# A change to a kernel

A Trainium2 kernel in Tile. Each change is traced through the code before it is run; then its result is given, and at the end why.

## The inputs

From the reference program:

~~~python
D_MODEL = 1024
BATCH = 1
SEQ = 256
DEPTH = 2
N_EVEN = (DEPTH + 1) // 2
N_ODD = DEPTH // 2
DN_ALPHA = (2.0 * DEPTH) ** 0.25
DN_BETA = (8.0 * DEPTH) ** -0.25
LN_EPS = 1e-5
NEG = -1e30
Q_BLOCK = 128
GM_WIDTH = D_MODEL // 2
GM_GROUPS = 4
GM_GROUP_DIM = GM_WIDTH // GM_GROUPS
GM_CHUNK = 128
MLA_HEADS = 8
MLA_NOPE = 64
MLA_ROPE = 32
MLA_V = 64
MLA_Q_RANK = D_MODEL // 4
MLA_KV_RANK = D_MODEL // 8
ROPE_BASE = 10000.0
AB_IN = 2 * GM_WIDTH + MLA_Q_RANK + MLA_KV_RANK + MLA_ROPE
AB_MIX = GM_WIDTH + MLA_HEADS * MLA_V
AB_SPLITS = (GM_WIDTH, 2 * GM_WIDTH, 2 * GM_WIDTH + MLA_Q_RANK,
             2 * GM_WIDTH + MLA_Q_RANK + MLA_KV_RANK)
NSA_HEADS = 16
NSA_GROUPS = 2
NSA_HPG = NSA_HEADS // NSA_GROUPS
NSA_DH = 64
NSA_CMP_LEN = 32
NSA_CMP_STRIDE = 16
NSA_CMP_HIDDEN = 256
NSA_SEL_LEN = 64
NSA_TOPK = 8
NSA_SEL_QBLOCK = 64
NSA_WINDOW = 512
NSA_BRANCHES = 3
NSA_KV = NSA_GROUPS * NSA_DH
C_MIX = NSA_HEADS * NSA_DH
NSA_FORCE = 1e4
MOE_GROUPS = 4
~~~

The reference program's inputs, by name, type and shape:

~~~text
x: float32 [1, 256, 1024]
positions: int32 [1, 256]
ab_w_in: float32 [1, 1024, 1440]
ab_gm_ln_g: float32 [1, 512]
ab_gm_ln_b: float32 [1, 512]
ab_gm_ws: float32 [1, 4, 128, 128]
ab_gm_bs: float32 [1, 4, 128]
ab_mla_q_norm: float32 [1, 256]
ab_mla_kv_norm: float32 [1, 128]
ab_mla_w_uq: float32 [1, 256, 768]
ab_mla_w_uk: float32 [1, 128, 512]
ab_mla_w_uv: float32 [1, 128, 512]
ab_w_o: float32 [1, 1024, 1024]
c_w_in: float32 [1, 1024, 1840]
c_cmp_pos: float32 [1, 2, 32, 64]
c_w_ck1: float32 [1, 2048, 256]
c_w_ck2: float32 [1, 256, 64]
c_w_cv1: float32 [1, 2048, 256]
c_w_cv2: float32 [1, 256, 64]
c_gate_b: float32 [1, 48]
c_w_o: float32 [1, 1024, 1024]
moe_w_rg: float32 [2, 1024, 4]
moe_b_rg: float32 [2, 4]
moe_w_re: float32 [2, 1024, 32]
moe_b_re: float32 [2, 32]
moe_w_gate: float32 [2, 32, 1024, 256]
moe_w_up: float32 [2, 32, 1024, 256]
moe_w_down: float32 [2, 32, 256, 1024]
ln1_g: float32 [2, 1024]
ln1_b: float32 [2, 1024]
ln2_g: float32 [2, 1024]
ln2_b: float32 [2, 1024]
~~~

## The kernel

This version passes the check below. Parts that the changes do not touch are left out, as marked.

~~~python
import math
from contextlib import ExitStack
from functools import partial
import numpy as np
import concourse.bass as bass
import concourse.tile as tile
from concourse import mybir
from concourse.masks import make_identity
F32 = mybir.dt.float32
F32R = mybir.dt.float32r
BF16 = mybir.dt.bfloat16
I32 = mybir.dt.int32
AF = mybir.ActivationFunctionType
ALU = mybir.AluOpType
AX = mybir.AxisListType.X
PSUM = bass.MemoryType.PSUM
SEQ, D = 256, 1024
ALPHA = float(4.0 ** 0.25)
EPS = 1e-5
NEG = -1e30
KC = D // 128
HEADS0, NOPE, ROPE = 8, 64, 32
SCALE0 = float((NOPE + ROPE) ** -0.5)
SCALE1 = 0.125
NBLK = 15
GELU_A = math.sqrt(0.044715)
GELU_B = math.sqrt(2.0 / math.pi)
NQ = 8
NR = 40
RING = 21
BUFS = (4, 4)
SM = (14, 5)
# ... lines 33 to 38 stand in the diff
         + [(f"WO{i}", 2048) for i in range(4)],
         [("KVC", 2048), ("NAT0", 1216), ("NAT1", 1472), ("KSW", 2048), ("CK0", 2048), ("CK1", 2048), ("CV0", 2048),
          ("CV1", 2048)] + [(f"Q{i}", 2048) for i in range(4)] + [(f"WO{i}", 2048) for i in range(4)])
ORDER = ("A0 P xTl P P A1 P V0 V1 U0 P U1 P xTh yTh P X P qT UQ UKV Z kT Y SG WO1 P yTl P P M M M WO3 P WO2 M  "
         "M M WO0 M M M P M M M P M P M P M M",
         "NAT1 P P NAT0 P KSW xTl xTh P P KVC P Q0 P P X Z P QA Y Q1 P P P CK0 CK1 CV1 CV0 Q2 P P QB Q3 M P M  "
         "M WO0 P M P M M WO2 M M P WO1 M WO3 M M P M M P M M M M M")
WARM = (4, 0)
W1 = (7, 0)
AUTO = (6, 7)
PV = (1,)
WP = ()
POOL = ((1, 3), (9, 10))
PLAN = dict(p=[-4.8, 1.9, 5.2, 7.3, 10.0, 15.9, 18.9, 24.2, 28.5, 36.3, 40.5, 46.0], spl=2.6, pq=0.65,
            nat=8.5, blk=[6.0, 15.5], cmp=[15.1, 17.1], key=10.2,
            net=[20.0, 20.4, 22.1, 22.5, 24.6, 25.1, 26.5], qe=2.4,
            cm=[[29.1, 30.3, 31.3, 32.3], [54.8, 55.7, 55.8, 58.4]],
            b=[22.2, 28.0, 35.7, 43.1, 50.6, 57.9, 63.5, 73.7], s=[-1.7, 0.0, 1.5], hi=1.1, ex=1.1, we=2.3,
# ... lines 57 to 64 stand in the diff
    c = np.zeros((128, C_END), np.float32)
    p = np.arange(128)
    c[:, C_IOTA:C_IOTA + 65] = np.arange(65)
    c[:, C_THR:C_THR + 7] = 32.0 * np.arange(1, 8)
    for m in range(30):
        c[:, C_SEL + m] = (p % 32) == m
    for t in range(2):
        for n in range(NBLK):
# ... lines 73 to 78 stand in the diff
    c[:, C_FRQ] = np.tile(freq, 8)
    for r in (0, 64):
        c[r:r + 32, C_FRQ + 1] = 0.25
        c[r:r + 32, C_FRQ + 2] = math.pi / 2
        c[r:r + 64, C_FRQ + 3] = 1.0
        c[r + 32:r + 48, C_FRQ + 3] = -1.0
    mask = np.where(p[:, None] >= p[None, :], 0.0, NEG)
    return c, np.concatenate([p[:, None] < p[None, :], mask], 1).astype(np.float32)
class Ring:
    def __init__(self, pool, nc, size):
        self.pool, self.nc = pool, nc
        self.items, self.tiles, self.at = [], {}, 0
        self.places = list(range(size))
    def add(self, key, src=None, cols=2048, dtype=F32):
        self.items.append((key, src, cols, dtype))
    def pump(self, upto=None):
        while self.at < len(self.items) and self.places and (upto is None or self.at < upto):
            key, src, cols, dtype = self.items[self.at]
            place = self.places.pop(0)
            t = self.pool.tile([128, 2048], dtype, name=f"ring{self.at}", tag=f"ring{place}", bufs=1)
# ... lines 99 to 104 left out
    def renew(self, key, dtype):
        place = self.tiles[key][1]
        self.renewed = getattr(self, "renewed", 0) + 1
        t = self.pool.tile([128, 2048], dtype, name=f"renewed{self.renewed}", tag=f"ring{place}", bufs=1)
        self.tiles[key] = (t, place)
    def free(self, *keys):
        self.places += [self.tiles[key][1] for key in keys]
        self.pump()
def trunk(ctx, tc, a, out):
    nc = tc.nc
    consts = ctx.enter_context(tc.tile_pool(name="consts", bufs=1))
    ringp = ctx.enter_context(tc.tile_pool(name="ring", bufs=1))
    work = ctx.enter_context(tc.tile_pool(name="work", bufs=1))
    psum = ctx.enter_context(tc.tile_pool(name="psum", bufs=1, space=PSUM))
    V, S, G, T = nc.vector, nc.scalar, nc.gpsimd, nc.tensor
    cnt = [0]
    def nm(p):
        cnt[0] += 1
        return f"{p}_{cnt[0]}"
    def w4(dt=F32):
        return work.tile([128, 1024], dt, name=nm("w4"), tag="w4", bufs=2)
    def p2(dt=F32):
        return work.tile([128, 512], dt, name=nm("p2"), tag="p2", bufs=BUFS[0])
# ... lines 128 to 131 left out
    def sm(n):
        size = 18 if n <= 18 else 64
        return work.tile([128, size], F32, name=nm("sm"), tag=f"s{size}", bufs={18: SM[0], 64: SM[1]}[size])[:, :n]
    def k1(dt=F32):
        return work.tile([128, 256], dt, name=nm("k1"), tag="k1", bufs=BUFS[1])
    def ps(tag):
        bufs = {"A": 2, "S": 2, "T": 2, "O": 1, "C": 1}[tag]
        return psum.tile([128, 512], F32, name=nm("ps" + tag), tag=tag, bufs=bufs)
    def mm(o, lhsT, rhs, start, stop):
        T.matmul(o, lhsT, rhs, start=start, stop=stop, skip_group_check=True)
    x = consts.tile([128, 2, D], F32, name="x")
    cst = consts.tile([128, C_END], F32, name="cst")
    tri = k1()
    posi = k1(I32)[:, 0:128]
# ... lines 146 to 150 left out
    ring = Ring(ringp, nc, RING)
    m0, m1, moe = a["m0"], a["m1"], a["moe"]
    pairs = [0, 0]
    def add(layer, names):
        slots = {n: (i, c) for i, (n, c) in enumerate(SLOTS[layer])}
        pre = 0
        for e in names.split():
# ... lines 158 to 165 left out
            elif e in slots:
                i, c = slots[e]
# ... lines 168 to 170 left out
        add_moe(layer, pre, 12 * len(QUADS[layer]))
        ring.add(("R", layer))
    def add_moe(l, lo, hi):
        for i in range(lo, hi):
            q = QUADS[l][i // 12]
            ring.add((l, q, i % 12), moe[l, q, i % 12])
    for l in range(2):
        add(l, ORDER[l])
    def load_router(l):
        wr[0] = work.tile([128, KC, NR], F32, name=f"wr{l}", tag="wr", bufs=1)
        nc.sync.dma_start(wr[0], a["wr"][l].rearrange("p (k n) -> p k n", k=KC))
    def first_loads():
# ... lines 183 to 189 left out
        dma(cst, a["cst"])
# ... lines 191 to 197 left out
    ident = consts.tile([128, 128], F32, name="ident")
# ... lines 199 to 207 left out
    def first_constants():
        make_identity(nc, ident)
        V.tensor_copy(idb, ident)
    def more_constants():
# ... lines 212 to 216 left out
        V.tensor_scalar(aident, ident, ALPHA, None, op0=ALU.mult)
        V.tensor_copy(maskb, tri[:, 128:256])
        V.tensor_copy(trib, tri[:, 0:128])
    def bcast_rows(o, row, n):
        for i in range(n):
            mm(o[:, i * 128:(i + 1) * 128], ident[:, row + i:row + i + 1].to_broadcast([128, 128]), vec, i == 0, True)
    def rsqrt(v, eps, scale=None):
        n = v.shape[-1]
        t, r = sm(n), sm(n)
        if scale is None:
            V.tensor_scalar(t, v, eps, None, op0=ALU.add)
        else:
            V.tensor_scalar(t, v, scale, eps, op0=ALU.mult, op1=ALU.add)
        G.tensor_tensor(r, t, mhalf[:, :n], op=ALU.pow)
        return r
    HALF = [slice(0, 512), slice(512, 1024)]
    turns = [0]
    def split(src, n, small=False, sub=None):
        if small:
            w = []
            turns[0] += 1
            for h in range(n // 512):
                w.append([quarter(small - 1, turns[0] % 2 * 2 + i) for i in range(2)] if h else (p2(F32R), p2(F32R)))
                evac_split(*w[h], src[:, HALF[h]])
# ... lines 241 to 244 left out
        S.activation(hi, src, AF.Copy)
        (sub or V).tensor_tensor(lo, src, hi.bitcast(F32), op=ALU.subtract)
        return key, (hi, lo)
    def evac_split(hi, lo, src):
        S.activation(hi, src, AF.Copy)
        V.tensor_tensor(lo, src, hi.bitcast(F32), op=ALU.subtract)
# ... lines 251 to 254 left out
    def transpose_x(h, l, t, f):
        p = ps("T")
        for i in range(4):
            k = 4 * f + i
            T.transpose(p[:, i * 128:(i + 1) * 128], x[:, t, k * 128:(k + 1) * 128], ident)
        sl = (slice(None), slice(4 * f, 4 * f + 4), slice(t * 128, (t + 1) * 128))
        p = p.rearrange("p (k n) -> p k n", k=4)
        S.activation(h[sl], p, AF.Copy)
        return lambda: V.tensor_tensor(l[sl], p, h[sl].bitcast(F32), op=ALU.subtract)
    def warm(n, tag="T"):
        if n == 0:
            return
        p = ps(tag)
# ... lines 268 to 272 left out
    class Fill:
# ... lines 274 to 283 left out
        def rest(self):
# ... lines 285 to 287 left out
    class Splits:
# ... lines 289 to 294 left out
        def ahead(self):
            if self.at < len(self.parts):
                key, c0, n, last = self.parts[self.at]
                self.ready.append(split(ring.get(key)[:, c0:c0 + n], n, self.layer + 1 if self.at in self.small else 0, G if self.at in self.pool else V))
                if last:
                    ring.free(key)
# ... lines 301 to 306 left out
        def done(self):
            key = self.out.pop(0)
            if key is not None:
                ring.free(key)
    def gelu2(o, src, n, shape=None):
        b, c = p2()[:, :n], p2()[:, :n]
        S.activation(b, src, AF.Square, scale=GELU_A)
        V.scalar_tensor_tensor(c, b, 1.0, src, op0=ALU.add, op1=ALU.mult)
        S.activation(b, c, AF.Tanh, scale=GELU_B)
# ... lines 316 to 319 left out
    def stats(src, st=None):
        if st is None:
            st = sm(12).rearrange("p (h s) -> p h s", h=2)
            for h in range(2):
                V.bn_stats(st[:, h], src[h])
        mv = sm(2)
        V.bn_aggr(mv, st)
        return mv[:, 0:1], rsqrt(mv[:, 1:2], EPS)
    def gain_bias(l):
        o = ring.get(("R", l))
        for i in range(4):
            p = ps("T")
            bcast_rows(p, 32 * l + 16 + 4 * i, 4)
            S.activation(o[:, 512 * i:512 * i + 512], p, AF.Copy)
        return o[:, 0:1024], o[:, 1024:2048]
    def router_prep(l):
        w = wr[0]
        g, b = [col[:, P_LN + 16 * l + 8 * j:P_LN + 16 * l + 8 * j + 8, None].to_broadcast([128, KC, NR]) for j in range(2)]
        t = p2()
        wb, sums = t[:, 0:KC * NR].rearrange("p (k n) -> p k n", k=KC), t[:, KC * NR:(KC + 2) * NR]
        G.tensor_tensor(wb, w, b, op=ALU.mult)
        G.tensor_tensor(w, w, g, op=ALU.mult)
        for i, v in enumerate((wb, w)):
            V.tensor_reduce(sums[:, i * NR:(i + 1) * NR], v.rearrange("p k n -> p n k"), axis=AX, op=ALU.add)
        p = ps("C")
        mm(p[:, 0:2 * NR], oneh.to_broadcast([128, 128]), sums, True, False)
        mm(p[:, 0:NR], ident[:, V_RB + l:V_RB + l + 1].to_broadcast([128, 128]), vec[:, 0:NR], False, True)
        r = work.tile([128, 2, NR], F32, name=nm("rb"), tag="rb", bufs=2)
# ... lines 348 to 354 left out
    def project(l):
        acc = [[ps("A"), ps("A")], [ps("S"), ps("S")]]
        ks = WO_ORDER[l]
        ws = Splits([((f"WO{k // 2}", l), k % 2 * 1024, 1024, k ^ 1 in ks[:j]) for j, k in enumerate(ks)], 1, SMALL, layer=l)
        ys = [y_parts(l, k) for k in range(KC)]
        held = []
        def products(t, i):
            k = ks[i]
            if i == 0:
                for h in range(2):
                    mm(acc[t][h], aident, x[:, t, HALF[h]], True, False)
            y = [part[:, t * 128:(t + 1) * 128] for part in ys[k]]
            for h in range(2):
                w = held[i][h] if i in SMALL else [part[:, HALF[h]] for part in held[i]]
                mm3(acc[t][h], y, w, False, i == KC - 1)
# ... lines 370 to 376 left out
        return acc, step, products
    def close_mixer(l, rb, acc, step, products):
        nn, nm_ = [], []
        def raw(t):
            for h in range(2):
                S.activation(x[:, t, HALF[h]], acc[t][h], AF.Copy)
            return x[:, t], *stats(acc[t])
        def affine(h, of):
            p = ps("T")
            bcast_rows(p, 32 * l + 8 * of + 4 * h, 4)
            for t in range(2):
                xs = x[:, t, HALF[h]]
                V.tensor_tensor(xs, xs, p, op=(ALU.mult, ALU.add)[of])
        affines = [partial(affine, h, of) for h in range(2) for of in range(2)]
        def normalise(t):
            n, mean, r = nn[t]
            nmr = sm(1)
            V.scalar_tensor_tensor(nmr, mean, -1.0, r, op0=ALU.mult, op1=ALU.mult)
            nm_.append(nmr)
            for h in range(2):
                S.activation(n[:, HALF[h]], n[:, HALF[h]], AF.Identity, bias=nmr, scale=r)
        def scaled(t, o):
            r, nmr = nn[t][2], nm_[t]
            lb, lg = sm(NR), sm(NR)
# ... lines 401 to 403 left out
        for j in range(AUTO[l], KC):
# ... lines 405 to 408 left out
        products(1, KC - LAG)
        o0 = logits(l, xt)
        for i in range(KC - LAG + 1, KC):
            products(1, i)
        ring.free(*[(k, l) for k in (("yTh", "yTl"), ("QA", "QB"))[l]], ("X", l))
        w32 = work.tile([128, 2, 32], F32, name=nm("w32"), tag="w32", bufs=1)
        lg0 = scaled(0, o0)
        nn.append(raw(1))
        acc2 = [[ps("A"), ps("A")], [ps("S"), ps("S")]]
        for h in range(2):
            mm(acc2[0][h], zerob, idb[:, None, :].to_broadcast([128, 4, 128]), True, False)
        warm(2)
        xt = transposed(nn[1][0], True)
        selb = work.tile([128, 2, 32], BF16, name=nm("selb"), tag="selb", bufs=1)
        weights0 = route(lg0, 0, selb, w32)
        normalise(1)
        o1 = logits(l, xt)
        for h in range(2):
# ... lines 427 to 433 stand in the diff
        warm(W1[1])
        c = P_LN + 16 * l
        xg = halves_of(w4())
        gain = col[:, c:c + 8], col[:, c + 8:c + 16]
        second = pick(dd, xg, gain)
        def rest():
# ... lines 440 to 446 stand in the diff
        for i, (t, h) in enumerate(steps):
            for t1, h1 in steps[begun:i + ahead]:
                V.scalar_tensor_tensor(x[:, t1, HALF[h1]], acc[t1][h1], mr[t1][0], g[:, HALF[h1]], op0=ALU.subtract, op1=ALU.mult)
            begun = max(begun, i + ahead)
            if i == 0:
                mean, r = mr[1]
                rest, nmr = x[:, 1, HALF[1]], sm(1)
                V.scalar_tensor_tensor(nmr, mean, -1.0, r, op0=ALU.mult, op1=ALU.mult)
                S.activation(rest, acc[1][1], AF.Identity, bias=nmr, scale=r)
                G.tensor_tensor(rest, rest, g[:, HALF[1]], op=ALU.mult)
                G.tensor_tensor(rest, rest, b[:, HALF[1]], op=ALU.add)
            V.scalar_tensor_tensor(x[:, t, HALF[h]], x[:, t, HALF[h]], mr[t][1], b[:, HALF[h]], op0=ALU.mult, op1=ALU.add)
            after(t, h)
        after(1, 1)
    def rotary():
        cs = k1()
        ang, rr, rk_, pf, pr = [t[:, i:i + 128] for t in (p2(), p2()) for i in (0, 128, 256)][:5]
        G.tensor_copy(pf, posi)
        G.tensor_scalar(ang, pf, cst[:, C_FRQ:C_FRQ + 1], None, op0=ALU.mult)
        G.tensor_scalar(rr, ang, 1.0 / (2 * math.pi), cst[:, C_FRQ + 1:C_FRQ + 2], op0=ALU.mult, op1=ALU.add)
        G.tensor_scalar(rk_, rr, 12582912.0, None, op0=ALU.add)
        G.tensor_scalar(rr, rk_, 12582912.0, None, op0=ALU.subtract)
        c1 = 6.28125
        c2 = float((np.array([2 * math.pi - c1], np.float32).view(np.uint32) & np.uint32(0xFFFFF000)).view(np.float32)[0])
        c3 = float(np.float32(2 * math.pi - c1 - c2))
# ... lines 472 to 474 left out
        G.tensor_scalar(rk_, ang, cst[:, C_FRQ + 2:C_FRQ + 3], 3.1415925, op0=ALU.add, op1=ALU.min)
        G.tensor_scalar(rr, rk_, -3.1415925, None, op0=ALU.max)
        G.memset(cs[:64], 1.0)
        def sine():
            for h in range(2):
                r = slice(64 * h, 64 * h + 64)
                S.activation(cs[64:128, 128 * h:128 * h + 128], rr[r], AF.Sin, scale=cst[r, C_FRQ + 3:C_FRQ + 4])
        return cs, sine
    def natural_rotary(cs):
        pt = ps("T")
        for t in range(2):
            T.transpose(pt[:, t * 128:(t + 1) * 128], cs[:, t * 128:(t + 1) * 128], ident)
        csn = k1()
        S.activation(csn, pt[:, :256], AF.Copy)
        return csn
    def mixer0():
        def halves(keys, width, depth=1):
            return Splits([(key, f * 2 * width, 2 * width, f == 1) for key in keys for f in range(2)], depth)
        def natural(ws, width, o):
            for i in range(4):
                w = ws.next()
                for t in range(2):
                    for kk in range(2):
                        k = 2 * i + kk
                        mm3(o[t][:, :width], (xh[:, k, t * 128:(t + 1) * 128], xl[:, k, t * 128:(t + 1) * 128]),
                            (w[0][:, kk * width:(kk + 1) * width], w[1][:, kk * width:(kk + 1) * width]), k == 0, k == KC - 1)
                    yield
                ws.done()
        pa = [ps("S"), ps("S")]
        with tc.manual_schedule():
            first_loads()
            xh = ring.get(("xTh", 0)).rearrange("p (k n) -> p k n", k=KC)
            xl = ring.get(("xTl", 0)).rearrange("p (k n) -> p k n", k=KC)
# ... lines 508 to 523 left out
        sc = w4()
        cqT = sc[:, 0:512].rearrange("p (k n) -> p k n", k=2)
        ckvT = sc[:, 512:768]
        g2 = w4().rearrange("p (t n) -> p t n", t=2)
# ... lines 528 to 536 left out
        for g in range(4):
            G.affine_select(ws[:, g], ws[:, g], pattern=[[1, 128]], compare_op=ALU.is_ge, fill=0.0, base=0,
                            channel_multiplier=-1)
        def gated():
            pv = [ps("A"), ps("A")]
# ... lines 542 to 547 left out
            pu = [ps("A"), ps("A")]
            for i in range(4):
                w = wu.next()
                for kk in range(2):
                    k = 2 * i + kk
                    for g in range(4):
# ... lines 554 to 558 left out
                        mm(o, wlo, xh[:, k], False, k == KC - 1)
                wu.done()
                if i < 2:
                    t = i
                    st, mv = sm(6), sm(2)
# ... lines 564 to 566 left out
                    V.scalar_tensor_tensor(g2[:, t], g2[:, t], mv[:, 0:1], sg[:, 0:512], op0=ALU.subtract, op1=ALU.mult)
                    V.scalar_tensor_tensor(g2[:, t], g2[:, t], r, sg[:, 512:1024], op0=ALU.mult, op1=ALU.add)
                yield
            ring.free(("xTh", 0), ("xTl", 0), "SG")
            for b in range(2):
                gelu2(ug[:, 2 * b:2 * b + 2].rearrange("p g n -> p (g n)"), pu[b], 512)
            for t in range(2):
                p = ps("C")
# ... lines 575 to 577 left out
                y = p2().rearrange("p (g n) -> p g n", g=4)
                n = slice(t * 128, (t + 1) * 128)
                V.scalar_tensor_tensor(y, p.rearrange("p (g n) -> p g n", g=4), 0.5, ug[:, :, n], op0=ALU.mult, op1=ALU.mult)
                evac_split(yh[:, 0:4, n], yl[:, 0:4, n], y)
# ... lines 582 to 584 left out
        for t in range(2):
            ss = sm(2)
            c = ug_[:, HALF[t]]
            S.activation(c[:, 0:256], pa[t][:, 0:256], AF.Square, scale=1.0 / 16.0, accum_out=ss[:, 0:1])
            S.activation(c[:, 256:384], pa[t][:, 256:384], AF.Square, scale=float(128 ** -0.5), accum_out=ss[:, 1:2])
# ... lines 590 to 593 left out
        for t in range(2):
            c, r = cl[t]
            G.memset(c[:, 384:448], 0.0)
            tmp = sm(64)
            ct, sn = csn[:, t * 128 + 64:t * 128 + 96], csn[:, t * 128 + 96:t * 128 + 128]
            V.tensor_tensor(tmp[:, 0:32], pa[t][:, 384:416], ct, op=ALU.mult)
# ... lines 600 to 607 left out
        for t in range(2):
            p = ps("T")
            for i in range(4):
                T.transpose(p[:, i * 128:(i + 1) * 128], cl[t][0][:, i * 128:(i + 1) * 128], ident)
            pt.append(p)
        rb = router_prep(0)
        for t in range(2):
            n = slice(t * 128, (t + 1) * 128)
            p = pt[t]
            for k in range(2):
                S.activation(cqT[:, k, n], p[:, k * 128:(k + 1) * 128], AF.Copy, scale=col[:, P_QN + k:P_QN + k + 1])
# ... lines 619 to 621 left out
        def qk_heads(hp):
            p = ps("S")
# ... lines 624 to 628 left out
            p = ps("C")
            mm(p[:, 0:256], ukv[:, hp * 128:(hp + 1) * 128], ckvT, True, True)
            for j in range(2):
                S.activation(kT[:64, 2 * hp + j], p[64 * j:64 * j + 64, 0:256], AF.Copy)
        def scores(hp):
            sx = [ps("S"), ps("S")]
# ... lines 635 to 641 left out
            pr, mx, nb, su, r = [quarter(0, hp % 2 * 2 + t) for t in range(2)], sm(4), sm(4), sm(4), sm(4)
            for t in range(2):
                w, e = 128 * (t + 1), slice(2 * t, 2 * t + 2)
                V.tensor_reduce(mx[:, e], sx[t][:, 0:2 * w].rearrange("p (h n) -> p h n", h=2), axis=AX, op=ALU.max)
                V.tensor_scalar(nb[:, e], mx[:, e], -SCALE0, None, op0=ALU.mult)
                for j in range(2):
                    S.activation(pr[t][:, j * w:(j + 1) * w], sx[t][:, j * w:(j + 1) * w], AF.Exp,
                                 bias=nb[:, 2 * t + j:2 * t + j + 1], scale=SCALE0, accum_out=su[:, 2 * t + j:2 * t + j + 1])
# ... lines 650 to 657 left out
            for j in range(2):
                p = ps("T")
                T.transpose(p[:, 0:128], pr[0][:, j * 128:(j + 1) * 128], ident)
                T.transpose(p[:, 128:256], pr[1][:, j * 256:j * 256 + 128], ident)
                T.transpose(p[:, 256:384], pr[1][:, j * 256 + 128:j * 256 + 256], ident)
                t = quarter(0, 6 + j)
                (S.activation(t[:, :384], p[:, :384], AF.Copy) if j == 0 else V.tensor_copy(t[:, :384], p[:, :384]))
                tt.append(t)
            yield
            o = ps("O")
# ... lines 668 to 675 left out
            p = ps("S")
# ... lines 677 to 700 left out
    def open_mixer1(acc, g, b, mr):
# ... lines 702 to 711 left out
        pn = [ps("C"), ps("O")]
# ... lines 713 to 722 left out
        late = []
# ... lines 724 to 746 left out
    def mixer1(xh, xl, pn):
# ... lines 748 to 754 left out
        out, part = {}, {}
# ... lines 756 to 844 left out
        nk = work.tile([128, 2, 16], F32, name="nk", tag="nk", bufs=1)
        def cleared():
            zz = sm(64)
# ... lines 848 to 850 left out
        def second():
            pk2 = tmp["pk2"] = ps("C")
# ... lines 853 to 857 left out
        def compressed_kv():
            pk2, kf, vcc = tmp["pk2"], sm(30), sm(64)
            V.tensor_scalar(kf[0:64], pk2[0:64, 0:30], 0.5, None, op0=ALU.mult)
            S.activation(vcc[0:120], pk2[0:120, 64:128], AF.Copy)
            kfv = kf[0:64].rearrange("p (g n) -> p g n", g=2)
            for r in range(2):
                rows = slice(r * 64, r * 64 + 64)
                V.tensor_copy(kcs[rows, 0, :, 0:15], kfv)
                V.tensor_tensor(kcs[rows, 1, :, 0:15], kfv, kcs[0:64, 0, :, 0:15].bitcast(F32), op=ALU.subtract)
            V.tensor_tensor(vb, vcc[0:120, None, :].to_broadcast([120, 8, 64]),
                            cst[0:120, C_BLK:C_BLK + 8, None].to_broadcast([120, 8, 64]), op=ALU.mult)
            ring.free(("NAT1", 1))
        cm, cts = {}, {}
        def cmp_scores(hb):
            pcm = ps("C").rearrange("p (t b n) -> p t b n", t=2, b=8, n=32)
# ... lines 873 to 877 left out
        def cmp_exp(hb):
            pcm = cm[hb]
            e = cm[hb] = p2()[:, 0:240].rearrange("p (t b n) -> p t b n", t=2, b=8)
            ef = e.rearrange("p t b n -> p (t b) n")
            mx = sm(16)
# ... lines 883 to 885 left out
            V.tensor_reduce(mx, ef, axis=AX, op=ALU.max)
            V.tensor_tensor(ef, ef, mx[:, :, None].to_broadcast([128, 16, 15]), op=ALU.subtract)
            S.activation(ef, ef, AF.Exp)
        def cmp_weigh(hb):
            e = cm[hb]
            ef = e.rearrange("p t b n -> p (t b) n")
            su, fac = sm(16), sm(16)
            V.tensor_reduce(su, ef, axis=AX, op=ALU.add)
# ... lines 894 to 901 left out
        def cmp_turn(hb):
            p = ps("C")
            for t in range(2):
                T.transpose(p[0:120, t * 128:(t + 1) * 128], cm[hb][:, t].rearrange("p b n -> p (b n)"), ident)
            ct = cts[hb] = k1()
            S.activation(ct[0:120], p[0:120, 0:256], AF.Copy)
        UNITS = ((0, 0, (0, 1)), (4, 1, (0,)), (6, 1, (1,)))
        sx, pr, fc, pt, oc = {}, {}, {}, {}, {}
        def scores(c, u):
            hb, ci = divmod(c, 4)
            _, t, gs = UNITS[u]
            if u == 0:
                fc[c] = sm(8), sm(8), sm(8), sm(8)
            sx[c, u] = ps("S")
            w, n = 128 * (t + 1), 2 * len(gs)
            sv = sx[c, u].rearrange("p (g b n) -> p g b n", g=len(gs), b=2)
            for i, g in enumerate(gs):
# ... lines 919 to 922 left out
        def highest(c, u):
            i0, t, gs = UNITS[u]
            n = 2 * len(gs)
            V.tensor_reduce(fc[c][0][:, i0:i0 + n], sx[c, u].rearrange("p (a n) -> p a n", a=n), axis=AX, op=ALU.max, negate=True)
        def exps(c, u):
            i0, t, gs = UNITS[u]
# ... lines 929 to 932 left out
            for i in range(2 * len(gs)):
                S.activation(p[:, i * w:(i + 1) * w], sx[c, u][:, i * w:(i + 1) * w], AF.Exp, bias=nb[:, i0 + i:i0 + i + 1],
                             accum_out=su[:, i0 + i:i0 + i + 1])
        def weigh(c, u):
            i0, t, gs = UNITS[u]
            n, w = 2 * len(gs), 128 * (t + 1)
# ... lines 939 to 942 left out
            V.tensor_tensor(fac[:, e].rearrange("p (g b) -> p g b", b=2), rs[:, e].rearrange("p (g b) -> p g b", b=2),
                            gv[:, t, 1:3, gs[0]:gs[-1] + 1, c].rearrange("p b g -> p g b"), op=ALU.mult)
# ... lines 945 to 950 left out
        def turn(c, j):
            g, b = divmod(j, 2)
            p = pt[c, j] = ps("T")
            T.transpose(p[:, 0:128], pr[c, 0][:, (2 * g + b) * 128:(2 * g + b + 1) * 128], ident)
            T.transpose(p[:, 128:256], pr[c, 1 + g][:, b * 256:b * 256 + 128], ident)
            T.transpose(p[:, 256:384], pr[c, 1 + g][:, b * 256 + 128:b * 256 + 256], ident)
        def turned(c, j):
            p = pt[c, j]
            t = pt[c, j] = quarter(1, 6 + j) if j < 2 else spare[:, 512 * j - 1024:512 * j - 512]
            (V.tensor_copy if j in PV else lambda o, i: S.activation(o, i, AF.Copy))(t[:, :384], p[:, :384])
        def apply(c, j):
            g, b = divmod(j, 2)
            if j == 0:
                oc[c] = ps("O")
# ... lines 965 to 972 left out
        def mixed(c):
            evac_split(*y_parts(1, c), oc[c][:, 0:256])
# ... lines 975 to 988 left out
        for f, t in zip((hidden, gathered, gelu_1, gelu_2, gelu_3, second, compressed_kv), Z["net"]):
# ... lines 990 to 993 left out
        for c in range(8):
            at(Z["p"][4 + c] + Z["qe"], queries, c)
            b = Z["b"][c]
            for u in range(3):
# ... lines 998 to 1000 left out
                at(t + Z["ex"], exps, c, u)
# ... lines 1002 to 1012 left out
        ring.free(("Y", 1), ("Z", 1))
        ring.renew(("X", 1), F32R)
    iota0, iota1 = cst[:, C_IOTA:C_IOTA + 32], cst[:, C_IOTA + 1:C_IOTA + 33]
    def bc(v, *shape):
        return v.to_broadcast([128, *shape])
    def transposed(n, act=False):
        xt = w4().rearrange("p (k n) -> p k n", k=KC)
        for f in range(2):
            p = ps("T")
            for i in range(4):
                k = 4 * f + i
                T.transpose(p[:, i * 128:(i + 1) * 128], n[:, k * 128:(k + 1) * 128], ident)
            dst = xt[:, 4 * f:4 * f + 4].rearrange("p k n -> p (k n)")
            (S.activation(dst, p, AF.Copy) if act or f == 0 else V.tensor_copy(dst, p))
        return xt
    def logits(l, xt):
        o = ps("C")[:, 0:NR]
        for k in range(KC):
            mm(o, xt[:, k], wr[0][:, k], k == 0, k == KC - 1)
        return o
    def route(o, t, selb, w32):
        buf = work.tile([128, 192], F32, name=nm("rt"), tag="rt", bufs=2)
        at = [0]
# ... lines 1036 to 1038 left out
        ix = work.tile([128, 16], mybir.dt.uint32, name=nm("ix"), tag="ix", bufs=2)
# ... lines 1040 to 1043 left out
        V.tensor_tensor(ne, iota0[:, 0:4], bc(ix[:, 0:1], 4), op=ALU.not_equal)
        V.scalar_tensor_tensor(em.rearrange("p (g e) -> p g e", g=4), bc(ne[:, :, None], 4, 8), NEG,
# ... lines 1046 to 1049 left out
        V.tensor_tensor(oh, bc(iota0[:, None, :], 2, 32), bc(ix[:, 8:10, None], 2, 32), op=ALU.is_equal)
        V.tensor_tensor(selb[:, t], oh[:, 0], oh[:, 1], op=ALU.add)
        def weights():
            at[0] = 117
            ng, ge, gs, d, p12, w = b(1), b(4), b(1), b(1), b(2), b(32)
            V.tensor_scalar(ng, gm[:, 0:1], -1.0, None, op0=ALU.mult)
            S.activation(ge, o[:, 0:4], AF.Exp, bias=ng, accum_out=gs)
            V.tensor_tensor(d, em8[:, 1:2], em8[:, 0:1], op=ALU.subtract)
            S.activation(d, d, AF.Exp)
            den = b(1)
            V.scalar_tensor_tensor(den, d, 1.0, gs, op0=ALU.add, op1=ALU.mult)
            V.reciprocal(den, den)
            V.tensor_scalar(p12[:, 0:1], den, 0.5, None, op0=ALU.mult)
            V.scalar_tensor_tensor(p12[:, 1:2], den, 0.5, d, op0=ALU.mult, op1=ALU.mult)
# ... lines 1064 to 1072 stand in the diff
        mm(p[:, 0:32], trib, selb[:, 0], False, False)
        mm(p[:, 32:64], trib, selb[:, 1], False, True)
# ... lines 1075 to 1105 stand in the diff
    def places(q, rt, base, new=None):
        dd = (new or p2)()
        rk = rt[0][:, :, 4 * q:4 * q + 4, None]
        if isinstance(base, float):
            at = C_IOTA + 1 - int(base)
            V.tensor_tensor(dd[:, 0:256].rearrange("p (t e s) -> p t e s", t=2, e=4), rk.to_broadcast([128, 2, 4, 32]),
                            cst[:, None, None, at:at + 32].to_broadcast([128, 2, 4, 32]), op=ALU.is_equal)
            return dd
        for t in range(2):
            V.scalar_tensor_tensor(dd[:, t * 128:(t + 1) * 128].rearrange("p (e s) -> p e s", e=4),
                                   rk[:, t].to_broadcast([128, 4, 32]), base,
                                   iota1[:, None, :].to_broadcast([128, 4, 32]), op0=ALU.add, op1=ALU.is_equal)
        return dd
    def pick(d, xg, gain=None):
        def half(f):
            p = [ps("T")] * 2 if gain is None else [ps("T"), ps("T")]
            for i in range(4):
                k = 4 * f + i
                for t in range(2):
                    mm(p[i // 2][:, i * 128:(i + 1) * 128], x[:, t, k * 128:(k + 1) * 128], d[:, t * 128:(t + 1) * 128], t == 0, t == 1)
            dst = xg[f]
            if gain is None:
                (S.activation(dst, p[0], AF.Copy) if f == 0 else V.tensor_copy(dst, p[0]))
                return
            for i in range(4):
                k = 4 * f + i
                n = slice(i * 128, (i + 1) * 128)
                if i // 2:
                    V.tensor_scalar(dst[:, n], p[1][:, n], gain[0][:, k:k + 1], gain[1][:, k:k + 1], op0=ALU.mult, op1=ALU.add)
                else:
                    S.activation(dst[:, n], p[0][:, n], AF.Identity, scale=gain[0][:, k:k + 1], bias=gain[1][:, k:k + 1])
        half(0)
        return lambda: half(1)
    def back(q, rt, dd, tr):
        d, dw = dd[:, 0:256], (p2() if dd.shape[1] == 256 else dd[:, 256:512])[:, 0:256]
        V.tensor_tensor(dw.rearrange("p (t e s) -> p t e s", t=2, e=4), d.rearrange("p (t e s) -> p t e s", t=2, e=4),
                        rt[1][:, :, 4 * q:4 * q + 4, None].to_broadcast([128, 2, 4, 32]), op=ALU.mult)
        p = ps(tr)
        for t in range(2):
            T.transpose(p[:, t * 128:(t + 1) * 128], d[:, t * 128:(t + 1) * 128], ident)
        for t in range(2):
            mm(p[:, 256:257], dw[:, t * 128:(t + 1) * 128], oneh, t == 0, t == 1)
        dt = k1(F32R)
        S.activation(dt, p[:, 0:256], AF.Copy)
        wsl = work.tile([128, 1], F32, name=nm("wsl"), tag="wsl", bufs=4)
        V.tensor_copy(wsl, p[:, 256:257])
# ... lines 1152 to 1163 stand in the diff
                late[0].pop(0)()
                if k == KC - 1:
                    late[0].pop(0)()
            slot = ring.get((l, q, k))
            for (xg, _, _), p in zip(gs, hp):
# ... lines 1169 to 1176 stand in the diff
            gs = [late[1]()]
        hs = []
        for (_, _, wsl), p in zip(gs, hp):
            e = p2()
            e, h = e[:, 0:256], e[:, 256:512]
            S.activation(e, p[:, 0:256], AF.Tanh, scale=0.5)
            V.scalar_tensor_tensor(e, e, 1.0, p[:, 0:256], op0=ALU.add, op1=ALU.mult)
            V.scalar_tensor_tensor(h, e, wsl, p[:, 256:512], op0=ALU.mult, op1=ALU.mult)
            hs.append((e, h))
        res = nxt() if nxt is not None else None
        hts = []
        for ht, h in hs:
            p = ps(tr)
            for f in range(2):
                T.transpose(p[:, f * 128:(f + 1) * 128], h[:, f * 128:(f + 1) * 128], ident)
            S.activation(ht, p[:, 0:256], AF.Copy)
            hts.append(ht)
        halves_ = [(0, 512, (8, 9)), (512, 1024, (10, 11))]
        if q == QUADS[l][-1]:
            halves_[1:] = [(512, 768, (10,)), (768, 1024, (11,))]
        st = [sm(18).rearrange("p (h s) -> p h s", h=3) for _ in range(2)] if last else None
        mr = []
        for i, (c0, c1, slots) in enumerate(halves_):
            yp, n = [ps("T")[:, :c1 - c0] for _ in gs], c1 - c0
            for f in range(2):
                slot = ring.get((l, q, slots[f % len(slots)]))
                for p, ht in zip(yp, hts):
# ... lines 1204 to 1210 stand in the diff
                    y = p2(F32R)
                    y = y[:, 0:256], y[:, 256:512]
                    evac_split(*y, p[:, c - c0:c - c0 + 256])
                    for part in y:
                        for t in range(2):
                            mm(acc[t][c // 512][:, c % 512:c % 512 + 256], dt[:, t * 128:(t + 1) * 128], part, False, False)
            if last:
                for t in range(2):
                    V.bn_stats(st[t][:, i], acc[t][c0 // 512][:, c0 % 512:c0 % 512 + n])
        if last:
            return [stats(None, s) for s in st]
# ... lines 1222 to 1231 stand in the diff
                    for h in range(2):
                        mm(acc[t][h], aident, x[:, t, HALF[h]], False, False)
            if i == 1 and l == 0:
# ... lines 1235 to 1241 stand in the diff
    for l in range(2):
        p = project(l)
        for j in range(AUTO[l]):
            p[1](j)
        with tc.manual_schedule():
            m = close_mixer(l, *m, *p)
        acc, gb, gs, rb1 = moe_layer(l, *m)
# ... lines 1249 to 1255 stand in the diff
                ln2(acc, *gb, mr, lambda t, h: nc.sync.dma_start(o[:, t, HALF[h]], x[:, t, HALF[h]]), 2)
                return
            m = open_mixer1(acc, *gb, mr)
        mixer1(*m)
        m = (rb1,)
def pack(i):
    z = lambda *s: np.zeros(s, np.float32)
    f = lambda k: np.asarray(i[k])
    def rows(w):
        return w.reshape(-1, 128, w.shape[-1]).transpose(1, 0, 2)
    m0 = z(12, 128, 2048)
    w = f("ab_w_in")[0]
    u, v, a = rows(w[:, 0:512]), rows(w[:, 512:1024]), rows(w[:, 1024:1440])
# ... lines 1269 to 1273 left out
    m0[4] = np.concatenate([uq, uq[..., 80:96], uq[..., 64:80]], -1).reshape(128, -1)
# ... lines 1275 to 1282 left out
    m1[0] = np.stack([kc, vc], 1).reshape(128, -1)
    nat = np.concatenate([vs, vw, rows(w[:, 1792:1840])], -1)
# ... lines 1285 to 1287 left out
    m1[3] = np.stack([ks, kw], 1).reshape(128, -1)
# ... lines 1289 to 1294 left out
    moe = np.empty((2, NQ, 12, 128, 2048), np.float32)
    gu = moe[:, :, 0:8].reshape(2, NQ, 8, 128, 4, 2, 256)
    for j, k in enumerate(("moe_w_gate", "moe_w_up")):
        gu[..., j, :] = f(k).reshape(2, NQ, 4, 8, 128, 256).transpose(0, 1, 3, 4, 2, 5)
    moe[:, :, 0:8] = gu.reshape(2, NQ, 8, 128, 2048)
    dn = f("moe_w_down").reshape(2, NQ, 4, 2, 128, 2, 512).transpose(0, 1, 5, 3, 4, 2, 6)
    moe[:, :, 8:12] = dn.reshape(2, NQ, 4, 128, 2048)
    for l in range(2):
        q = QUADS[l][-1]
        dn = f("moe_w_down")[l, 4 * q:4 * q + 4, :, 512:].reshape(4, 2, 128, 2, 256)
        moe[l, q, 10:12] = dn.transpose(3, 2, 0, 1, 4).reshape(2, 128, 2048)
# ... lines 1306 to 1317 left out
    col[:, P_QN:P_QN + 2] = f("ab_mla_q_norm")[0].reshape(2, 128).T
    col[:, P_KVN] = f("ab_mla_kv_norm")[0]
    col[:, P_POS:P_POS + 32] = f("c_cmp_pos")[0].reshape(2, 16, 2, 64).transpose(2, 3, 0, 1).reshape(128, 32)
    for l in range(2):
        for j, k in enumerate(("ln1_g", "ln1_b")):
            c = P_LN + 16 * l + 8 * j
            col[:, c:c + 8] = f(k)[l].reshape(8, 128).T
    cst, tri = constants()
# ... lines 1326 to 1328 left out
    return {"x": f("x"), "pos": f("positions"), "m0": m0, "m1": m1, "moe": moe, "vec": vec, "col": col,
            "wr": np.ascontiguousarray(wr).reshape(2, 128, KC * NR), "cst": cst, "tri": tri}
def kernel(**inputs):
    import concourse.bacc as _bacc
    from concourse.bass_utils import run_bass_kernel_spmd as _run
    arrays = {f"in_{k}": np.ascontiguousarray(v) for k, v in pack(inputs).items()}
# ... lines 1335 to 1337 left out
    out = nc.dram_tensor("out", (1, SEQ, D), F32, kind="ExternalOutput").ap()
# ... lines 1339 to 1342 left out
~~~

## The check

Each version is built for the chip and then run in the instruction-level simulator with its race detector on. The run must end, and the outputs must be finite and agree with the reference within bounds. A version can fail by a data race, a semaphore race, a deadlock, NaN or inf, wrong values, a read of memory that it has not written, or a refusal by the build. The simulator fills memory that was never written with NaN and refuses most reads of bytes that still belong to an earlier tile. Tile gives a tile its slot at its first write; tiles of one tag take their slots in the order in which the code first writes them, while other ready work may be reordered; a deadlock over slots is found when the kernel is built.

## Change 1, to the kernel above

~~~diff
--- before.py
+++ after.py
@@ -33,6 +33,7 @@
 STATIC_CHUNKS = ([1, 1, 1, 1, 1, 1, 1, 1], [1, 1, 1, 1, 1, 1, 2, 2])
 QUADS = ([0, 1, 2, 3, 4, 5, 6, 7], [0, 4, 6, 7, 1, 2, 5, 3])
 LAG = 2
+OVERFLOW_AT = 6
 W3 = (7, 6)
 SMALL = (0, 2, 4, 6)
 SLOTS = ([("A0", 1664), ("A1", 1664), ("V0", 2048), ("V1", 2048), ("UQ", 2048), ("UKV", 1536), ("U0", 2048), ("U1", 2048)]
@@ -57,8 +58,8 @@
             t=[5.0, 5.3, 6.6, 8.4], cp=0.4, av=1.0, ca=10.1, ev=10.8,
             dt=[0, 2.9, 0, 5.7, 0.0, -0.7, 0.1, 0.9])
 WO_ORDER = ([4, 5, 6, 0, 1, 2, 3, 7], [0, 1, 2, 3, 4, 5, 6, 7])
-C_IOTA, C_THR, C_SEL, C_CMP, C_BLK, C_FRQ, C_END = np.cumsum(
-    [0, 65, 7, 30, 32, 8, 4]).tolist()
+C_IOTA, C_THR, C_SEL, C_CMP, C_BLK, C_FRQ, C_CAP, C_END = np.cumsum(
+    [0, 65, 7, 30, 32, 8, 4, 16]).tolist()
 V_GMG, V_GMB, V_GMS, V_RB, V_GATE = 64, 68, 72, 76, 78
 P_QN, P_KVN, P_POS, P_LN, P_END = 0, 2, 3, 35, 67
 def constants():
@@ -73,6 +74,8 @@
             c[:, C_CMP + t * 16 + n] = (t * 128 + p) >= 16 * n + 31
     for b in range(8):
         c[:, C_BLK + b] = 0.5 * ((p // NBLK) == b)
+    for l in range(2):
+        c[:, C_CAP + 8 * l:C_CAP + 8 * l + 8] = 32.0 * np.array(STATIC_CHUNKS[l])
     half = ROPE // 2
     freq = np.exp(np.float32(-math.log(10000.0)) * np.arange(half, dtype=np.float32)
                   / np.float32(half)).astype(np.float32)
@@ -427,7 +430,7 @@
             mm(acc2[1][h], zerob, idb[:, None, :].to_broadcast([128, 4, 128]), True, False)
         warm(W1[0])
         weights1 = route(scaled(1, o1), 1, selb, w32)
-        rk, ct, counts = rank(selb)
+        rk, ct, counts = rank(l, selb)
         rt = rk, w32, ct
         dd = places(0, rt, 0.0, k1)
         counts()
@@ -440,7 +443,7 @@
             weights0()
             weights1()
             return (xg, *back(0, rt, dd, "O"))
-        return rt, acc2, (xg, [second] + affines, rest, (weights0, weights1), gain)
+        return rt, acc2, (xg, [second] + affines, rest)
     def ln2(acc, g, b, mr, after, ahead=1):
         steps = [(0, 0), (0, 1), (1, 0)]
         begun = 0
@@ -1064,9 +1067,9 @@
             V.tensor_scalar(w, oh[:, 0], p12[:, 0:1], None, op0=ALU.mult)
             V.scalar_tensor_tensor(w32[:, t], oh[:, 1], p12[:, 1:2], w, op0=ALU.mult, op1=ALU.add)
         return weights
-    def rank(selb):
+    def rank(l, selb):
         rk = work.tile([128, 2, 32], F32, name=nm("rk"), tag="rk", bufs=1)
-        ct = work.tile([128, 8], I32, name=nm("ct"), tag="ct", bufs=1)
+        ct = work.tile([128, 9], I32, name=nm("ct"), tag="ct", bufs=1)
         p = ps("T")
         mm(p[:, 32:64], oneb, selb[:, 0], True, False)
         mm(p[:, 64:96], oneb, selb[:, 0], False, False)
@@ -1075,31 +1078,74 @@
         mm(p[:, 64:96], oneb, selb[:, 1], False, True)
         V.scalar_tensor_tensor(rk, p[:, 0:64].rearrange("p (t e) -> p t e", t=2), 1.0, selb, op0=ALU.add, op1=ALU.mult)
         def counts():
+            most = sm(16)
+            V.tensor_reduce(most[:, 0:8], p[:, 64:96].rearrange("p (q e) -> p q e", q=8), axis=AX, op=ALU.max)
+            V.tensor_copy(ct[:, 0:8], most[:, 0:8])
+            V.tensor_tensor(most[:, 8:16], most[:, 0:8], cst[:, C_CAP + 8 * l:C_CAP + 8 * l + 8], op=ALU.is_gt)
             with nc.allow_low_precision("counts"):
-                V.tensor_reduce(ct, p[:, 64:96].rearrange("p (q e) -> p q e", q=8), axis=AX, op=ALU.max)
+                V.tensor_reduce(ct[:, 8:9], most[:, 8:16], axis=AX, op=ALU.add)
         return rk, ct, counts
-    def overflow(l, q, rt, acc, before=(), gain=None):
-        n0 = STATIC_CHUNKS[l][q]
+    def overflow(l, rt, acc):
         ct = rt[2]
-        count = nc.values_load(ct[0:1, q:q + 1], min_val=0, max_val=SEQ,
-                               skip_runtime_bounds_check_because="the tokens of one expert")
-        with tc.If(count > 32 * n0):
-            for f in before:
-                f()
+        def value(i, most):
+            return nc.values_load(ct[0:1, i:i + 1], min_val=0, max_val=most,
+                                  skip_runtime_bounds_check_because="a count")
+        with tc.If(value(8, 8) > 0):
             base = work.tile([128, 1], F32, name=nm("base"), tag="base", bufs=1)
-            V.memset(base, -32.0 * n0)
-            cf, ex = sm(1), sm(7)
             nx = work.tile([128, 1], I32, name=nm("nx"), tag="nx", bufs=1)
-            V.tensor_copy(cf, ct[:, q:q + 1])
-            V.tensor_tensor(ex, bc(cf, 7), cst[:, C_THR:C_THR + 7], op=ALU.is_gt)
-            with nc.allow_low_precision("chunks"):
-                V.tensor_reduce(nx, ex, axis=AX, op=ALU.add)
-            n = nc.values_load(nx[0:1, 0:1], min_val=0, max_val=7,
-                               skip_runtime_bounds_check_because="a sum of seven zeros and ones")
-            with tc.For_i(n0, n + 1):
-                g = gather(q, rt, base, "O", gain)
-                experts(l, q, [g], acc, False, False, "O")
-                V.tensor_scalar(base, base, -32.0, None, op0=ALU.add)
+            for q in range(NQ):
+                n0 = STATIC_CHUNKS[l][q]
+                with tc.If(value(q, SEQ) > 32 * n0):
+                    V.memset(base, -32.0 * n0)
+                    cf, ex = sm(1), sm(7)
+                    V.tensor_copy(cf, ct[:, q:q + 1])
+                    V.tensor_tensor(ex, bc(cf, 7), cst[:, C_THR:C_THR + 7], op=ALU.is_gt)
+                    with nc.allow_low_precision("chunks"):
+                        V.tensor_reduce(nx, ex, axis=AX, op=ALU.add)
+                    n = nc.values_load(nx[0:1, 0:1], min_val=0, max_val=7,
+                                       skip_runtime_bounds_check_because="a sum of seven zeros and ones")
+                    with tc.For_i(n0, n + 1):
+                        more(l, q, gather(q, rt, base, "O"), acc)
+                        V.tensor_scalar(base, base, -32.0, None, op0=ALU.add)
+    def more(l, q, g, acc):
+        xg, dt, wsl = g
+        def piece(k, j):
+            w = p2()
+            nc.sync.dma_start(w, moe[l, q, k][:, j * 512:(j + 1) * 512])
+            return w
+        p = ps("C")
+        for k in range(KC):
+            for j in range(4):
+                mm(p[32 * j:32 * j + 32], xg[k // 4][:, k % 4 * 128 + 32 * j:k % 4 * 128 + 32 * j + 32], piece(k, j),
+                   k == 0, k == KC - 1)
+        e, ht = p2(), k1()
+        e, h = e[:, 0:256], e[:, 256:512]
+        S.activation(e, p[:, 0:256], AF.Tanh, scale=0.5)
+        V.scalar_tensor_tensor(e, e, 1.0, p[:, 0:256], op0=ALU.add, op1=ALU.mult)
+        V.scalar_tensor_tensor(h, e, wsl, p[:, 256:512], op0=ALU.mult, op1=ALU.mult)
+        p = ps("T")
+        for f in range(2):
+            T.transpose(p[:, f * 128:(f + 1) * 128], h[:, f * 128:(f + 1) * 128], ident)
+        S.activation(ht, p[:, 0:256], AF.Copy)
+        for c0 in (0, 512):
+            yp = ps("T")
+            for f in range(2):
+                for j in range(4):
+                    hf = ht[:, f * 128 + 32 * j:f * 128 + 32 * j + 32]
+                    o = yp[32 * j:32 * j + 32]
+                    if c0 and q == QUADS[l][-1]:
+                        for i in range(2):
+                            mm(o[:, i * 256:(i + 1) * 256], hf, piece(10 + i, j)[:, f * 256:(f + 1) * 256],
+                               f == 0 and i == 0, f == 1)
+                    else:
+                        mm(o, hf, piece((8, 10)[c0 // 512] + f, j), f == 0, f == 1)
+            for c in range(c0, c0 + 512, 256):
+                y = p2(F32R)
+                y = y[:, 0:256], y[:, 256:512]
+                evac_split(*y, yp[:, c - c0:c - c0 + 256])
+                for part in y:
+                    for t in range(2):
+                        mm(acc[t][c // 512][:, c % 512:c % 512 + 256], dt[:, t * 128:(t + 1) * 128], part, False, False)
     def gathers(l, rt, q):
         n = STATIC_CHUNKS[l][q]
         return [gather(q, rt, -32.0 * c, "O" if n == 1 else "T") for c in range(n)]
@@ -1152,12 +1198,12 @@
         return dt, wsl
     def halves_of(t):
         return t[:, HALF[0]], t[:, HALF[1]]
-    def gather(q, rt, base, tr, gain=None):
+    def gather(q, rt, base, tr):
         dd = places(q, rt, base)
-        xg = halves_of(w4()) if isinstance(base, float) else (p2(), p2())
-        pick(dd, xg, gain)()
+        xg = halves_of(w4())
+        pick(dd, xg)()
         return xg, *back(q, rt, dd, tr)
-    def experts(l, q, gs, acc, last, stream, tr, nxt=None, late=None):
+    def experts(l, q, gs, acc, last, tr, nxt=None, late=None):
         hp = [ps("CO"[i]) for i in range(len(gs))]
         for k in range(KC):
             if late and k >= KC // 2:
@@ -1169,8 +1215,7 @@
                 for j in range(4):
                     mm(p[32 * j:32 * j + 32], xg[k // 4][:, k % 4 * 128 + 32 * j:k % 4 * 128 + 32 * j + 32],
                        slot[:, j * 512:(j + 1) * 512], k == 0, k == KC - 1)
-            if stream:
-                ring.free((l, q, k))
+            ring.free((l, q, k))
             if last:
                 warm(WARM[0], "O")
         if late:
@@ -1204,7 +1249,7 @@
                     for j in range(4):
                         c = j * 512 + (f * n if n < 512 else 0)
                         mm(p[32 * j:32 * j + 32], ht[:, f * 128 + 32 * j:f * 128 + 32 * j + 32], slot[:, c:c + n], f == 0, f == 1)
-                if stream and (f or len(slots) == 2):
+                if f or len(slots) == 2:
                     ring.free((l, q, slots[f % len(slots)]))
             for p, (_, dt, _) in zip(yp, gs):
                 for c in range(c0, c1, 256):
@@ -1222,10 +1267,11 @@
         return res
     def moe_layer(l, rt, acc, begun):
         rb = None
-        gs, late = [(begun[0], None, None)], begun[1:3]
+        gs, late = [(begun[0], None, None)], begun[1:]
         for i, q in enumerate(QUADS[l][:-1]):
-            overflow(l, q, rt, acc, *(() if i else begun[3:]))
-            gs = experts(l, q, gs, acc, False, True, "O" if STATIC_CHUNKS[l][q] == 1 else "T",
+            if i == OVERFLOW_AT:
+                overflow(l, rt, acc)
+            gs = experts(l, q, gs, acc, False, "O" if STATIC_CHUNKS[l][q] == 1 else "T",
                          lambda: gathers(l, rt, QUADS[l][i + 1]), None if i else late)
             if i == 0:
                 for t in range(2):
@@ -1235,7 +1281,6 @@
                 load_router(1)
             if i == 2 and l == 0:
                 rb = router_prep(1)
-        overflow(l, QUADS[l][-1], rt, acc)
         return acc, gain_bias(l), gs, rb
     o = out.rearrange("b (t p) d -> p (b t) d", p=128)
     m = mixer0()
@@ -1249,7 +1294,7 @@
         tc.no_sync_barrier()
         with tc.manual_schedule():
             q = QUADS[l][-1]
-            mr = experts(l, q, gs, acc, True, True, "O" if STATIC_CHUNKS[l][q] == 1 else "T")
+            mr = experts(l, q, gs, acc, True, "O" if STATIC_CHUNKS[l][q] == 1 else "T")
         tc.no_sync_barrier()
         with tc.manual_schedule():
             if l == 1:
~~~

### Trace

**Step 1. The hunks in order.**
- Constants: `OVERFLOW_AT = 6` is new. `C_CAP` adds 16 columns after `C_FRQ`, and `constants()` fills them with `32.0 * STATIC_CHUNKS[l]`.
- `close_mixer`: `rank(l, selb)`; the returned tuple loses `(weights0, weights1)` and `gain`.
- - `rank`: `ct` grows to nine I32 columns; `counts` gains an `sm(16)` tile `most` and now has four Vector instructions.
- `overflow`: one outer `tc.If`, eight inner ones, and a `For_i` in each. `base` and `nx` are shared by all eight.
- `more`: new body; weights arrive by DMA into `p2`; PSUM tags C and T; `k1` for `ht`.
- `gather`: always `w4`, no `gain`. `experts`: no `stream`.
- `moe_layer`: one `overflow` at i == 6; the others and the last one go.

**Step 2. Constant columns.** The cumsum now ends at 0+65+7+30+32+8+4+16 = 162. `C_CAP` = 146, so the layers take 146..153 and 154..161, both inside `C_END`. The earlier offsets do not move. `dma(cst, a["cst"])` loads the whole tile, so the new bytes are written by the same transfer as the old ones. Growth is 64 bytes per partition, plus 4 for `ct`, before padding.

**Step 3. `counts`.** The reduce reads `p[:, 64:96]` as 8 groups of 4 and writes eight fp32 values to `most[:, 0:8]`. `tensor_copy` casts these integers to `ct[:, 0:8]`, so `ct[0:1, q]` means what it meant. `is_gt` has two SBUF inputs, `most` and `cst`, both starting at partition 0, which is the same quadrant. The sum into `ct[:, 8:9]` is I32 and stands under `allow_low_precision`, so that builder check is covered. Maximum is 8, and `value(8, 8)` allows it. Index q of `C_CAP` matches the (q e) order of the experts.
Slots: `most` is one more s18 tile among 14. Before it, `raw` takes st, mv, t and r for each t, and `normalise` one; their last readers are in `scaled(1, o1)`, earlier in code. No slot depends on a later release.

**Step 4. Does anything before i = 6 need the removed work?** `begun` is `(xg, [second] + affines, rest)` and `late = begun[1:]`, a pair. In `experts` at i = 0, k = 4, 5, 6 each pop one closure and k = 7 pops two: five pops for `second` and four affines. Then `late[1]()` runs `rest`, which calls `weights0`, `weights1` and `back`. By i = 6, `w32` is written and x carries gain and bias, so a `gather` without `gain` is right. The old `before` and `gain` served only the i = 0 case.

**Step 5. Is the moved sum complete?** The `for q in range(NQ)` covers all eight groups. `acc` receives only `False, False` matmuls, so additions before i = 6 count the same. Group 7 of layer 0 and group 3 of layer 1, last in `QUADS`, are included; their static parts come later. The sum does not depend on order beyond rounding.

**Step 6. Slots at the overflow point.** Question: with `w4` at two buffers, is one free for `gather`? Pending `gs` belongs to `QUADS[l][6]`: q = 6 in layer 0, q = 5 in layer 1. `STATIC_CHUNKS[0][6]` = 1 and `STATIC_CHUNKS[1][5]` = 1, so one `w4` is held and one is free. At an index whose group has two chunks there would be none; 6 avoids it.
`k1`: pending dt, the new dt and `ht`, three of four. `wsl`: two of four. `p2`: the pending `gs` holds none; `dd` is done after `back`, whose `dw` is its second half. In `more` a weight piece lives for one matmul, `e`/`h` share one tile, and `y` takes one. Each release precedes the next need in code order.

**Step 7. PSUM in `more`.** A and S hold `acc`: four banks. C, O and two T make eight. `p = ps("C")`: hp of i = 5 has been read by then. For j = 0..3 the output starts at partition 32j, and start comes at k == 0. The Trainium skill's PSUM page says a first matmul clears the bits of its bank over the quadrants written, so each j clears only its own quadrant. k = 0 overwrites, k = 4 and k = 7 add.
Last group, c0 = 512: order is (f=0,i=0) start, (0,1), (1,0), (1,1). The first clears the whole bank in that quadrant; (0,1) finds clear bits in columns 256..511 and overwrites; f = 1 adds to both. This is the disjoint-column idiom that page allows.

**Step 8. Weight indices.** `gu` lays columns out as 4 experts × (256 gate, 256 up), so `piece(k, j)` gives expert j's 512. `dn` is (half, f, p, e, 512), so slot 8 + 2·half + f; `(8, 10)[c0 // 512] + f` gives 8, 9, 10, 11. For the last group, `transpose(3, 2, 0, 1, 4)` is (i, p, e, f, 256): slot 10 + i, column j·512 + f·256, as in `piece(10 + i, j)[:, f * 256:(f + 1) * 256]`. Each piece is [128, 512] fp32 and both matmul operands are fp32; dt and y are both F32R, as in `experts`.

**Step 9. Loops.** With count 70 and n0 = 1, `ex` holds 70 > 32 and 70 > 64, so n = 2, and `For_i(1, 3)` runs chunks 1 and 2 with base -32 and -64. With n0 = 2 and 70: chunk 2 only, base -64. Count 32 gives no entry in either test.

**Step 10. `base` and `nx` across sibling Ifs.** Each inner If begins with `V.memset(base, ...)` and writes `nx` before `values_load`, so no read relies on a skipped block. Both get a slot in the q = 0 block and are used through q = 7; whether the builder accepts a tile first written inside one If and rewritten in a sibling is not shown by the printed lines. The tags have one user per layer, so nothing else competes for the slot.

**Step 11. Removed blocks.** The old Ifs also separated the auto-scheduled stretches. Dependencies on x, acc and ring tiles follow tile accesses, and first writes per tag keep code order, so i = 0..5 running together changes timing only. `experts` calls match the shorter signature in both places, and `ring.free` runs as it did with `stream` True.

**Step 12. Forecast.** No fault was found. The riskiest new access is the second `w4` inside the overflow, closed by `STATIC_CHUNKS` at index 6. What stays open is the builder's treatment of `base` and `nx` in nested Ifs. A pass is expected.

Verdict before the run: it passes the check (chance of passing: 76 in 100).

### Result

The version deadlocked.

~~~text
DeadlockException: Deadlock detected!
Tile w4_268_2140 (needed by I-2091, BassTileConditionalBlock from kernel.py::1093) is waiting for a slot of tag 'w4' of pool 'work' (bufs=2); only 1 of that tag's slots is held (by w4_250_1995), but this control-flow block can't start until as many are free as its body uses.
Tile ring131_4219 (needed by I-4220, InstDMACopy from kernel.py::103) is waiting for a slot of tag 'ring1' of pool 'ring' (bufs=1); all of that tag's slots are held by ring110_1819.
Tile ring132_4225 (needed by I-4226, InstDMACopy from kernel.py::103) is waiting for a slot of tag 'ring20' of pool 'ring' (bufs=1); all of that tag's slots are held by ring111_1825.
Tile ring133_4231 (needed by I-4232, InstDMACopy from kernel.py::103) is waiting for a slot of tag 'ring3' of pool 'ring' (bufs=1); all of that tag's slots are held by ring112_1831.
Tile ring135_4242 (needed by I-4243, InstDMACopy from kernel.py::103) is waiting for a slot of tag 'ring18' of pool 'ring' (bufs=1); all of that tag's slots are held by ring114_1843.
Tile ring138_4258 (needed by I-4259, InstDMACopy from kernel.py::103) is waiting for a slot of tag 'ring13' of pool 'ring' (bufs=1); all of that tag's slots are held by ring117_1918.
Tile ring140_4311 (needed by I-4312, InstDMACopy from kernel.py::103) is waiting for a slot of tag 'ring14' of pool 'ring' (bufs=1); all of that tag's slots are held by ring119_1945.
If the tiles on a line above must be live at the same time, raise bufs= for their tag or give some of them another tag.
  line 1384, in kernel: with tile.TileContext(nc) as tc, ExitStack() as ctx:
~~~

## Trying a fix

The message's first line belongs to the outer `tc.If` of `overflow`: it needs w4 slots for its whole body, and `w4_250_1995` holds one of two. That holder is the static group at index 6, gathered by `nxt` inside `experts` at i = 5 and read after the block. The body has eight `gather` calls, each taking `w4()`; the refusal with one slot free shows that both slots are asked for. Step 6 counted one live tile. The change's `w4()` in `gather` and the merged block set this off. The ring lines likely follow, their holders waiting behind the block. The same pending group also holds a `k1` and a `wsl`, against sixteen and eight such tiles in the body and four slots each. A repair must leave all three tags free, so index 6's gather moves behind the block; returning only `xg` to `p2` would leave `dt` and `wsl` held.

~~~diff
--- before.py
+++ after.py
@@ -1272,6 +1272,7 @@
             if i == OVERFLOW_AT:
                 overflow(l, rt, acc)
+                gs = gathers(l, rt, q)
             gs = experts(l, q, gs, acc, False, "O" if STATIC_CHUNKS[l][q] == 1 else "T",
-                         lambda: gathers(l, rt, QUADS[l][i + 1]), None if i else late)
+                         None if i + 1 == OVERFLOW_AT else lambda: gathers(l, rt, QUADS[l][i + 1]), None if i else late)
             if i == 0:
                 for t in range(2):
~~~

At i = 5 `experts` gathers nothing and returns None, and `gs` is set again after the overflow before any read. No `w4`, `k1` or `wsl` tile then spans the block, and first writes per tag keep the later gather behind it. The old body wrote more than four `p2` tiles with four slots, so the demand is not the plain tile count. Open risks are another tag held across the block, the nested blocks sharing `base` and `nx`, and values in `more`. Chance of passing: 77 in 100.

The patched version passed the check.

The run confirms that with the index 6 gather behind the block the build ends and the outputs agree; it was in the simulator, not on a chip. The patch cures the fault; the index 6 gather no longer stands inside `experts` at i = 5. "A repair must leave all three tags free" goes further than the message, which names only `w4` for the block; a repair could also change which tags the body takes. Whether `k1` or `wsl` alone would deadlock was not run.

## Why change 1 failed

A Tile control-flow block starts only when each tag whose tiles are first written inside it has as many free slots as the block's whole body uses; the rule comes from the message's "can't start until as many are free as its body uses". A tile that is written before the block and read only behind it can therefore hold the block up for good. The passing kernel also opened its Ifs with `gs` pending, but there `gather` took `(p2(), p2())` for a non-float base, so the body used no w4.

On a chip. The build stops while the instructions are being ordered, so no program exists and nothing reaches a chip.

The trace in hindsight. Step 6 failed in what it drew from "one `w4` is held and one is free", a count that the message confirms. It counted live tiles along one trip of one gather, assuming that one free slot lets the block begin. What the block reserves for its whole traced body was never asked. The deleted `if isinstance(base, float) else (p2(), p2())` pointed to the fault. "three of four" for `k1` and "two of four" for `wsl` rest on the same peak count; the patched version leaves neither tag held by a pending `gs`, so its pass does not test those counts.

Step 1 noted "always `w4`, no `gain`", yet no step asked why overflow gathers had used p2. Step 11's "timing only" speaks of i = 0..5 without the old blocks, and the message says nothing against that; the start condition of the block that remains was asked in no step. Step 12 named the right access and closed it with `STATIC_CHUNKS`, which only shows that one slot is held, not that one is enough. Its open point, `base` and `nx` in sibling Ifs, was no fault: the patched version keeps those lines and passed.

To carry over. When a change puts a use of a tag inside a Tile control-flow block, list the tiles of that tag live across the block and check the remaining slots against what the whole body uses, not against one trip's peak. That use is not the plain number of tiles: the body here takes eight `w4` tiles from two slots, and the patched version builds once no pending gather holds one.
